# A change to a kernel

A Trainium2 kernel in raw Bass. Each change is traced through the code before it is run; then its result is given, and at the end why.

## The inputs

From the reference program:

~~~python
D_MODEL = 1024
BATCH = 1
SEQ = 256
DEPTH = 2
D_FF = 3 * D_MODEL
FFN_CONV = 3
N_BRANCH = 3
LRU_WIDTH = D_MODEL // 2
LRU_BLOCKS = 8
LRU_BLOCK_DIM = LRU_WIDTH // LRU_BLOCKS
LRU_CONV = 4
LRU_C = 8.0
DIFF_HEADS = 4
DIFF_HEAD_DIM = D_MODEL // 16
DIFF_WIDTH = DIFF_HEADS * 2 * DIFF_HEAD_DIM
ROT_DIM = DIFF_HEAD_DIM // 4
ROPE_THETA = 500000.0
Q_BLOCK = 128
RWKV_HEAD_DIM = 64
RWKV_WIDTH = D_MODEL // 2
RWKV_HEADS = RWKV_WIDTH // RWKV_HEAD_DIM
DECAY_LORA = 64
AAA_LORA = 64
GATE_LORA = 128
MV_LORA = 32
RWKV_COLS = 3 * RWKV_WIDTH + DECAY_LORA + AAA_LORA + GATE_LORA
NORM_EPS = 1e-6
SUBLN_EPS = 1e-5
GN_EPS = 64e-5
O_LX = N_BRANCH * D_MODEL
O_LY = O_LX + LRU_WIDTH
O_Q = O_LY + LRU_WIDTH
O_K = O_Q + DIFF_WIDTH
O_V = O_K + DIFF_WIDTH
O_RW = O_V + DIFF_WIDTH
IN_COLS = O_RW + RWKV_COLS
kernel_name = "hybrid_rglru_diffattn_rwkv7_adaln_block"
~~~

The reference program's inputs, by name, type and shape:

~~~text
x: float32 [1, 256, 1024]
c: float32 [1, 1024]
positions: int32 [1, 256]
w_mod: float32 [2, 1024, 6144]
b_mod: float32 [2, 6144]
norm1_g: float32 [2, 1024]
norm2_g: float32 [2, 1024]
final_g: float32 [1024]
w_in: float32 [2, 1024, 7424]
w_merge_a: float32 [2, 512, 1024]
w_merge_b: float32 [2, 512, 1024]
w_merge_c: float32 [2, 512, 1024]
w_out: float32 [2, 1024, 1024]
lru_conv_w: float32 [2, 4, 512]
lru_conv_b: float32 [2, 512]
lru_wa: float32 [2, 8, 64, 64]
lru_ba: float32 [2, 8, 64]
lru_wx: float32 [2, 8, 64, 64]
lru_bx: float32 [2, 8, 64]
lru_lambda: float32 [2, 512]
diff_lq1: float32 [2, 64]
diff_lk1: float32 [2, 64]
diff_lq2: float32 [2, 64]
diff_lk2: float32 [2, 64]
diff_subln_g: float32 [2, 128]
rwkv_mu: float32 [2, 1792]
rwkv_w0: float32 [2, 512]
rwkv_w2: float32 [2, 64, 512]
rwkv_a0: float32 [2, 512]
rwkv_a2: float32 [2, 64, 512]
rwkv_g2: float32 [2, 128, 512]
rwkv_kk: float32 [2, 512]
rwkv_ka: float32 [2, 512]
rwkv_rk: float32 [2, 8, 64]
rwkv_lnx_g: float32 [2, 512]
rwkv_lnx_b: float32 [2, 512]
rwkv_v0: float32 [1, 512]
rwkv_v1: float32 [1, 1024, 32]
rwkv_v2: float32 [1, 32, 512]
rwkv_vmu: float32 [1, 32]
ffn_up: float32 [2, 1024, 6144]
ffn_conv_w: float32 [2, 3, 6144]
ffn_conv_b: float32 [2, 6144]
ffn_down: float32 [2, 3072, 1024]
~~~

## The kernel

This version passes the check below. Parts that the changes do not touch are left out, as marked.

~~~python
import math
from contextlib import ExitStack
import numpy as np
import concourse.bass as bass
from concourse import mybir
ALU = mybir.AluOpType
ACT = mybir.ActivationFunctionType
F32 = mybir.dt.float32
F32R = mybir.dt.float32r
I32 = mybir.dt.int32
AX_X = mybir.AxisListType.X
P = 128
D = 1024
S = 256
L = 2
KT = D // P
W = 512
WT = W // P
# ... lines 19 to 21 left out
RW, LR, AT, GA, OU, UP, DN, PAIRS = 0, 7, 11, 17, 35, 39, 63, 75
# ... lines 23 to 25 left out
SLOTS = 4
PAIR = 2048
# ... lines 28 to 42 left out
WL, WG, WA, WX = 0, 512, 1024, 1536
# ... lines 44 to 116 left out
def trunk_kernel(nc, wmain, wmod, small, v1v2, params, consts, lqk, x_t, positions, y_t):
    ctx = ExitStack()
    with ctx:
        def sb(name, shape, dt=F32):
            return ctx.enter_context(nc.sbuf_tensor(name, shape, dt))
        def sem(name):
            return ctx.enter_context(nc.semaphore(name))
        X = sb("X", [P, KT, S])
        H = sb("H", [P, KT, S])
        at_h = nc.sbuf_base - KT * S * 4
        at_ring = nc.sbuf_base
        ring = sb("ring", [P, SLOTS, PAIR])
# ... lines 129 to 139 left out
        at_r = nc.sbuf_base
        R = sb("R", [P, 24, S])
# ... lines 142 to 149 left out
        E = sb("E", [P, WT, S])
# ... lines 151 to 155 left out
        TK = sb("TK", [P, 16, S])
        WH = nc.alloc_sbuf_tensor_at("WH", [P, 2, PAIR], F32R, offset=at_k)
        WLO = nc.alloc_sbuf_tensor_at("WLO", [P, 2, PAIR], F32R, offset=at_k + 16 * S * 4)
        HH = nc.alloc_sbuf_tensor_at("HH", [P, KT, S], F32R, offset=at_y)
        HL = nc.alloc_sbuf_tensor_at("HL", [P, KT, S], F32R, offset=at_tk + 8 * S * 4)
        GH = nc.alloc_sbuf_tensor_at("GH", [P, FT, S], F32R, offset=at_g)
        GL = nc.alloc_sbuf_tensor_at("GL", [P, FT, S], F32R, offset=at_r)
        OWR = nc.alloc_sbuf_tensor_at("OWR", [P, 2, PAIR], F32R, offset=at_r)
        OWT = nc.alloc_sbuf_tensor_at("OWT", [P, 2, PAIR], F32R, offset=at_tk)
        OWH = [OWR[:, 0, :], OWR[:, 1, :], OWT[:, 0, :], OWT[:, 1, :]]
# ... lines 166 to 171 stand in the diff
        HGL = nc.alloc_sbuf_tensor_at("HGL", [P, KT, S], F32R, offset=at_h)
        YH = nc.alloc_sbuf_tensor_at("YH", [P, WT, S], F32R, offset=at_r + 20 * S * 4)
        YAL = nc.alloc_sbuf_tensor_at("YAL", [P, WT, S], F32R, offset=at_y)
        YBL = nc.alloc_sbuf_tensor_at("YBL", [P, WT, S], F32R, offset=at_y + WT * S * 4)
        YCH = nc.alloc_sbuf_tensor_at("YCH", [P, WT, S], F32R, offset=at_kk)
        YCL = nc.alloc_sbuf_tensor_at("YCL", [P, WT, S], F32R, offset=at_ab)
# ... lines 178 to 187 left out
        ps = ctx.enter_context(nc.psum_tensor("ps", [P, 8, 512], F32))
# ... lines 189 to 192 left out
        ZX, XC, LRA, LRI = TK[:, 0:4, :], TK[:, 4:8, :], TK[:, 8:12, :], TK[:, 12:16, :]
# ... lines 194 to 227 left out
        def chunk_of(buf, l, x):
# ... lines 229 to 231 left out
            at = slice(2 * P * j, 2 * P * j + 2 * P)
            if kind == "merge":
                return buf[:, s, :].rearrange("p (m c) -> p m c", m=4)[:, :, at]
            two = buf[:, s:s + 2, :] if s < 3 else buf[:, 0:4:3, :]
            return two.rearrange("p s (m c) -> p s m c", m=2)[:, :, :, at]
        def chunk_high(x):
            flat_ = WC[:, x % 4, :] if x % 4 < 2 else WCG[:, x % 4 - 2, :]
# ... lines 239 to 244 stand in the diff
            return ps[:, b, :].rearrange("p (m s) -> p m s", s=CH)
        def by_chunk(ap, c):
# ... lines 247 to 255 left out
        def duo(b):
            return ps[:, b, :].rearrange("p (t s) -> p t s", t=2)
        s_w = [sem(f"pair_landed{i}") for i in range(SLOTS)]
# ... lines 259 to 263 left out
        pair_done = sem("pair_done")
# ... lines 265 to 269 left out
        h_pre, h_ready = sem("h_scaled"), sem("h_ready")
        step = sem("dve_step")
        astep = sem("act_step")
        lora_z, lora_t, lora_mm, lora_act = sem("lora_shifted"), sem("lora_activated"), sem("lora_products"), sem("lora_read")
        zv_up, zv_ready, vf_moved, v_ready = sem("value_lora_up"), sem("value_lora_shifted"), sem("v_first_moved"), sem("v_ready")
        kk_raw, kk_sq, kk_mm, kk_rt = sem("kk_raw"), sem("kk_squared"), sem("kk_summed"), sem("kk_rooted")
# ... lines 276 to 282 left out
        rot_mm, rope_mul, qk_ready = sem("rotated"), sem("rotated_read"), sem("qk_ready")
# ... lines 284 to 300 left out
        i_ready, s_masks = sem("identities_ready"), sem("masks_landed")
        hg_ready, hgl_ready = sem("gate_input_high_ready"), sem("gate_input_low_ready")
# ... lines 303 to 308 stand in the diff
        gn_inv = sem("norm_inverse_root")
        mg_ready, merged = sem("two_branches_merged"), sem("merged_ready")
# ... lines 311 to 315 left out
        n_step, n_astep = [0], [0]
        def tick(n):
            n[0] += 1
            return 1
        block = ctx.enter_context(nc.Block())
        @block.sync
        def _(sp):
# ... lines 323 to 327 left out
            sp.dma_start(ring[:, 0, :], wmain[0]).then_inc(s_w[0], 16)
            sp.dma_start(C[:, 0:2 * P], consts[:, 0:2 * P]).then_inc(s_par, 16)
            sp.dma_start(C[:, 2 * P:NC_], consts[:, AT_ROT:AT_ROT + NC_ - 2 * P]).then_inc(s_par, 16)
            sp.dma_start(E[:, 0:2, :].rearrange("p a b -> p (a b)"), lqk.partition_broadcast(P)).then_inc(s_par, 16)
            sp.dma_start(YA[:, 0, :].bitcast(I32), positions.partition_broadcast(P)).then_inc(s_par, 16)
            def pair(g):
                if g >= PAIRS and g < PAIRS + SLOTS:
                    sp.wait_ge(lo_ready, 2 * (g - UP - SLOTS + 1))
                elif g >= SLOTS:
                    sp.wait_ge(pair_done, g - SLOTS + 1)
                sp.dma_start(ring[:, g % SLOTS, :], wmain[row_of(g)]).then_inc(s_w[g % SLOTS], 16)
            for l in range(L):
# ... lines 340 to 347 left out
                for i in range(2):
                    for par in range(2):
                        at = WA + W * i
# ... lines 351 to 406 left out
        def _(act):
# ... lines 408 to 411 left out
            def squares(n, a=0, b=KT):
# ... lines 413 to 426 left out
                A(RT[:, :], ps[:, 4, 0:S], ACT.Ln, bias=sm[:, EPS6:EPS6 + 1], scale=1.0 / D).then_inc(astep, tick(n_astep))
                act.wait_ge(astep, n_astep[0])
                A(RT[:, :], RT[:, :], ACT.Exp, scale=-0.5).then_inc(x_rt, 1)
            def shifts(n, u):
                for m in range(KT):
# ... lines 432 to 434 left out
                    if n % 2:
                        if m == 0:
                            act.wait_ge(pair_done, PAIRS * (n // 2) + OU)
                        A(HH[:, m, :], H[:, m, :], ACT.Identity, bias=mod[:, u, m:m + 1]).then_inc(hh_ready, 1)
                    else:
                        A(H[:, m, :], H[:, m, :], ACT.Identity, bias=mod[:, u, m:m + 1]).then_inc(h_ready, 1)
            def evac(l, k, out, func=ACT.Identity, scale=1.0):
                g = PAIRS * l + k
                act.wait_ge(pair_done, g + 1)
                return A(out, duo(g % 4), func, scale=scale).then_inc(bank_free[g % 4], 1)
            for l in range(L):
                squares(2 * l)
                shifts(2 * l, 1 if l == 0 else 7)
                if l == 0:
                    act.wait_ge(pre_dve, 3)
                    A(sm[:, 24:28], sm[:, 24:28], ACT.Exp).then_inc(pre_act, 1)
                    A(sm[:, 40:48], sm[:, 40:48], ACT.Exp, scale=-1.0).then_inc(pre_act, 1)
                    act.wait_ge(pre_act, 3)
                    A(sm[:, 48:56], sm[:, 40:48], ACT.Ln, bias=sm[:, ONE1:ONE1 + 1]).then_inc(pre_act, 1)
# ... lines 454 to 460 left out
                A(YA[:, 1, :], YA[:, 1, :], ACT.Tanh, scale=0.5).then_inc(lora_t, 1)
                act.wait_ge(lora_t, 3 * l + 2)
                A(YA[:, 1, :], YA[:, 1, :], ACT.Copy, scale=0.5, bias=0.5).then_inc(lora_t, 1)
                evac(l, 3, G[:, 6:8, :])
                base = 10 * l
                for i, (dst, h) in enumerate(((LD, 0), (AB, 4))):
                    act.wait_ge(lora_mm, 3 * l + i + 1)
                    for j in range(4):
                        A(dst[:, j, :], duo(4 + 2 * i + j // 2)[:, j % 2, :], ACT.Tanh, scale=0.5,
                          bias=PH[:, l, h + j:h + j + 1]).then_inc(lora_act, 1)
                evac(l, 4, G[:, 8:10, :])
                evac(l, 5, G[:, 10:12, :])
# ... lines 473 to 478 stand in the diff
                    A(RT[0:32, :], ps[0:32, 6, 0:S], ACT.Copy).then_inc(zv_up, 1)
                    act.wait_ge(zv_up, 3)
# ... lines 481 to 503 stand in the diff
                    g = PAIRS * l + k
                    if j == 0:
                        for q in range(2 if kind == "gate" else 1):
                            act.wait_ge(s_w[(g + q) % 4], 16 * ((g + q) // 4 + 1))
                    if x >= 4:
                        act.wait_ge(chunk_done, NCHUNK * l + x - 3)
                    A(chunk_high(x), chunk_of(ring, l, x), ACT.Copy).then_inc(wh_ready, 1)
                def gate_out(u):
                    _, n, k, _ = UNITS[u]
                    g, r, half = PAIRS * l + k, min(n // 2, 1), n % 2
                    act.wait_ge(pair_done, g + 2)
                    if n >= 4:
                        act.wait_ge(mg_ready, 4 * l + 2 * half + 2)
                    for t, b in enumerate(unit_banks(u)):
# ... lines 518 to 524 left out
                def act_chunks(a, b):
                    for x in range(a, b):
                        weights_high(x)
                act.wait_ge(cc_ready, l + 1)
                act.wait_ge(kk_used, l + 1)
                A(sm[:, GF:GF + 12], sm[:, GF:GF + 12], ACT.Exp).then_inc(exps, 1)
                A(E[:, :, :], CUM, ACT.Exp).then_inc(exps, 1)
                A(LRI, CUM, ACT.Exp, scale=-1.0).then_inc(exps, 1)
                act.wait_ge(cm_ready, l + 1)
                A(LRA, LRA, ACT.Exp).then_inc(exps, 1)
                for k in range(AT, AT + 6):
                    if l and k == AT:
                        act.wait_ge(v_ready, 2)
# ... lines 538 to 543 stand in the diff
                for i in range(2):
                    for j in range(4):
# ... lines 546 to 551 stand in the diff
                act_chunks(4, 5)
                act.wait_ge(la_ready, 4 * (l + 1))
                A(E[:, :, :], LRA, ACT.Exp).then_inc(la_act, 1)
                A(ZX, LRA, ACT.Tanh).then_inc(la_act, 1)
                act_chunks(5, 6)
                act.wait_ge(lq_ready, l + 1)
                A(LRA, LRA, ACT.Sqrt, scale=-1.0).then_inc(lq_rt, 1)
                act_chunks(6, 8)
                for tt in range(2):
# ... lines 561 to 563 left out
                    for c in range(2):
                        for h in range(4):
                            A(sc[:, c, h, :], sc[:, c, h, :], ACT.Exp, scale=0.125, bias=sm[:, MX + 4 * c + h:MX + 4 * c + h + 1],
                              accum_out=sm[:, ls + 4 * c + h:ls + 4 * c + h + 1]).then_inc(p_exp, 1)
                    if tt == 0:
                        gate_out(0)
                        act_chunks(8, 9)
                        act.wait_ge(ya_ready, 4 * (l + 1))
                        act.wait_ge(qk_ready, 4 * (l + 1))
                        A(YH[:, :, :], YA[:, :, :], ACT.Copy).then_inc(yh_ready, 1)
                        act_chunks(9, 13)
                gate_out(1)
                act_chunks(13, 14)
                for n, (kt, qt) in enumerate(((0, 0), (0, 1), (1, 1))):
# ... lines 578 to 584 stand in the diff
                for n in range(2):
                    act.wait_ge(as_mm, 2 * l + n + 1)
                    A(E[:, 2 * n:2 * n + 2, :], duo(5 + n), ACT.Ln, scale=1.0 / P, bias=sm[:, EPS5:EPS5 + 1]).then_inc(astep, tick(n_astep))
                for n in range(2):
                    act.wait_ge(astep, n_astep[0] - 1 + n)
                    A(E[:, 2 * n:2 * n + 2, :], E[:, 2 * n:2 * n + 2, :], ACT.Exp, scale=-0.5).then_inc(as_rt, 1)
# ... lines 591 to 597 stand in the diff
                        act.wait_ge(ya_ready, 4 * (l + 1))
                        act.wait_ge(pt_mm, 3 * (l + 1))
                    A(tok(n // 2)[:, n % 2, :], ps[:, 4 + n % 4, :], ACT.Copy).then_inc(tk_ev, 1)
                act_chunks(17, 18)
                for tt in range(2):
                    act.wait_ge(w1_mm, 4 * l + 2 * tt + 2)
                    A(WY[:, tt, :], ps[:, 6 + tt, :], ACT.Copy).then_inc(w1_ev, 1)
                act.wait_ge(yb_ready, 2 * (l + 1))
                act.wait_ge(chunk_done, NCHUNK * l + 16)
                A(YH[:, :, :], YB[:, :, :], ACT.Copy).then_inc(yh_ready, 1)
                act_chunks(18, 22)
                gate_out(5)
                act_chunks(22, 27)
                for c in range(2):
                    act.wait_ge(zy_mm, 6 * l + 2)
                    A(by_chunk(KK, c), ps[:, 4 + c, :].rearrange("p (t j s) -> p t j s", t=2, s=CH), ACT.Copy).then_inc(zy_ev, 1)
                for tt in range(2):
                    act.wait_ge(zy_mm, 6 * l + 4 + 2 * tt)
                    A(WY[:, tt, :], ps[:, 6 + tt, :], ACT.Copy).then_inc(zy_ev, 1)
                act_chunks(27, 30)
                for c in range(2):
                    act.wait_ge(o_mm, 4 * (l + 1))
                    A(by_chunk(AB, c), ps[:, 6 + c, :].rearrange("p (t j s) -> p t j s", t=2, s=CH), ACT.Copy).then_inc(o_ev, 1)
                for b in range(2):
                    act.wait_ge(gn_c, 2 * l + b + 1)
                    A(E[:, 2 * b:2 * b + 2, :], AB[:, 2 * b:2 * b + 2, :], ACT.Square).then_inc(gn_sq, 1)
                act_chunks(30, 32)
                for b in range(2):
                    act.wait_ge(gn_mm, 4 * l + 3 + b)
                    A(E[:, 2 * b:2 * b + 2, :], duo(6 + b), ACT.Ln, scale=1.0 / 64, bias=sm[:, EPSG:EPSG + 1]).then_inc(gn_rt, 1)
                for b in range(2):
                    act.wait_ge(gn_rt, 2 * l + 1 + b)
                    A(E[:, 2 * b:2 * b + 2, :], E[:, 2 * b:2 * b + 2, :], ACT.Exp, scale=-0.5).then_inc(gn_inv, 1)
                act_chunks(32, 33)
                for b in range(2):
                    act.wait_ge(yc_ready, 2 * l + b + 1)
                    A(YCH[:, 2 * b:2 * b + 2, :], AB[:, 2 * b:2 * b + 2, :], ACT.Copy).then_inc(yh_ready, 1)
# ... lines 635 to 638 left out
                def out_high(j):
                    g = PAIRS * l + OU + j
                    act.wait_ge(s_w[g % 4], 16 * (g // 4 + 1))
                    A(OWH[j], ring[:, g % 4, :], ACT.Copy).then_inc(oh_ready, 1)
                def merged_high(k):
                    act.wait_ge(mt_mm, 4 * l + k + 1)
                    A(MH[:, 2 * k:2 * k + 2, :], duo(4 + k), ACT.Copy).then_inc(mh_ready, 1)
# ... lines 646 to 654 left out
                def high(i, n, early=False):
                    b = (g0 + n) % 4
                    act.wait_ge(s_w[b], i * 16 + 16 * ((g0 + n) // 4 + 1))
                    for h in range(2):
                        part = slice(h * D, h * D + D)
# ... lines 660 to 709 left out
        def _(dve):
            V = nc.vector
            def after():
                dve.wait_ge(step, n_step[0])
# ... lines 714 to 796 left out
            def mod_beside(n):
                for _ in range(n):
                    mod_block(beside[0])
                    beside[0] += 1
# ... lines 801 to 820 left out
            for l in range(L):
# ... lines 822 to 849 left out
                mod_beside(2)
# ... lines 851 to 855 left out
                V.tensor_tensor(cum4, cum4, along(mids, CH), ALU.subtract).then_inc(step, tick(n_step))
# ... lines 857 to 861 left out
                    V.tensor_scalar(BON[:, j, :], AB[:, j, :], -1.0, col(l, "ka", j), ALU.add, ALU.mult).then_inc(step, tick(n_step))
                after()
# ... lines 864 to 869 stand in the diff
                if l:
                    dve.wait_ge(vf_moved, 1)
# ... lines 872 to 876 left out
                if l:
                    dve.wait_ge(zv_up, 2)
                    zv, zd = RT[0:32, :], Acol
                    V.tensor_tensor(YB[0:32, 2, 1:S], zv[:, 0:S - 1], zv[:, 1:S], ALU.subtract).then_inc(step, tick(n_step))
# ... lines 881 to 884 left out
                    V.tensor_tensor(VF, VF, V_, ALU.subtract).then_inc(step, tick(n_step))
                    dve.wait_ge(zv_up, 7)
                    V.tensor_scalar(E[:, :, :], E[:, :, :], 0.5, 0.5, ALU.mult, ALU.add).then_inc(step, tick(n_step))
                    after()
# ... lines 889 to 909 stand in the diff
                V.tensor_tensor(K_, K_, LRI, ALU.mult).then_inc(feat, 1)
                after()
# ... lines 912 to 924 stand in the diff
                                                   ALU.mult, ALU.add)
                        if d == 3:
                            i.then_inc(xc_ready, 1)
                        else:
                            i.then_inc(step, tick(n_step))
                for b in range(4):
# ... lines 931 to 937 stand in the diff
                    after()
                    dve.wait_ge(rope_mul, 4 * l + b + 1)
                    V.tensor_tensor(qk, qk, tmp, ALU.add).then_inc(qk_ready, 1)
                    if b == 0:
                        dve.wait_ge(lora_act, 10 * (l + 1))
                        dve.wait_ge(bon_ready, 2 * (l + 1))
                        for j in range(4):
                            V.scalar_tensor_tensor(BON[:, j, :], BON[:, j, :], col(l, "lnb", j), GG[:, j, :], ALU.add, ALU.mult).then_inc(gg_ready, 1)
# ... lines 946 to 952 stand in the diff
                    V.tensor_tensor(chunk_of(RLO, l, x), chunk_of(ring, l, x), chunk_high(x).bitcast(F32), ALU.subtract).then_inc(wl_ready, 1)
                def gated(p):
# ... lines 955 to 958 left out
                    dve.wait_ge(pair_done, g + 1)
                    for b in unit_banks(v):
                        dve.wait_ge(bank_free[b], EMPTIED[gv][b] + 1)
                    for t, b in enumerate(unit_banks(u)):
# ... lines 963 to 970 left out
                def dve_chunks(a, b):
                    for x in range(a, b):
                        u = ENDS.get(x - 3)
                        if u in (3, 4, 6):
                            gated(UNITS[u][1])
                        weights_low(x)
                def branch_low(n, out, y, high):
                    dve.wait_ge(yh_ready, 4 * l + n + 1)
                    V.tensor_tensor(out, y, high.bitcast(F32), ALU.subtract).then_inc(yl_ready, 1)
                def read_scores(tt):
                    sc = S0 if tt == 0 else S1
                    for n, (t, c, h0, nh) in enumerate(SCORES):
# ... lines 983 to 990 left out
                        else:
                            V.tensor_tensor(sc[:, c, h0:h0 + 2, :], duo(b), over(C[:, NEG0:NEG0 + 2 * P], 2), ALU.add).then_inc(sc_read, 1)
# ... lines 993 to 999 left out
                def weights(tt):
# ... lines 1001 to 1003 left out
                    V.reciprocal(sm[:, ls:ls + 8], sm[:, ls:ls + 8]).then_inc(step, tick(n_step))
# ... lines 1005 to 1008 left out
                        V.tensor_scalar(sc[:, 0, h, :], sc[:, 0, h, :], sm[:, ls + h:ls + h + 1], None, ALU.mult).then_inc(step, tick(n_step))
                    after()
# ... lines 1011 to 1023 stand in the diff
                    dve.wait_ge(lr_act, 8 * l + j + 1)
                    V.tensor_scalar(LRA[:, j, :], LRA[:, j, :], 1.0, sm[:, N8 + 4 * l + j:N8 + 4 * l + j + 1], ALU.add, ALU.mult).then_inc(la_ready, 1)
# ... lines 1026 to 1029 left out
                V.tensor_tensor(LRA, E[:, :, :], E[:, :, :], ALU.mult).then_inc(step, tick(n_step))
                after()
                V.scalar_tensor_tensor(LRA, LRA, 1.0, ZX, ALU.add, ALU.mult).then_inc(lq_ready, 1)
                dve_chunks(5, 6)
                dve.wait_ge(lq_rt, l + 1)
                V.scalar_tensor_tensor(LRI, LRA, 0.5, XC, ALU.mult, ALU.mult).then_inc(step, tick(n_step))
                dve_chunks(6, 7)
                after()
                for j in range(4):
                    V.tensor_tensor_scan(ZX[:, j, :], E[:, j, :], LRI[:, j, :], 0.0, ALU.mult, ALU.add).then_inc(step, tick(n_step))
                after()
                for k in (LR + 2, LR + 3):
                    g = PAIRS * l + k
                    dve.wait_ge(bank_free[g % 4], EMPTIED[g][g % 4] + 1)
                for j in range(4):
                    V.tensor_tensor(YA[:, j, :], YA[:, j, :], ZX[:, j, :], ALU.mult).then_inc(ya_ready, 1)
                dve_chunks(7, 8)
                read_scores(1)
                dve_chunks(10, 11)
                weights(0)
                dve_chunks(11, 12)
# ... lines 1051 to 1063 stand in the diff
                    m = over(every_other(small_mask(mask), odd), 8)
                    return V.tensor_tensor(E[:, at, :].rearrange("p (j n) -> p j n", j=8), every_other(src, odd), m, ALU.mult)
                dve.wait_ge(s_masks, 64)
                base = NSTEP * l
                mm0 = SOLVED[-1] * l
                for n, (kind, par, v, b) in enumerate(STEPS):
# ... lines 1070 to 1072 left out
                    elif kind == "n":
                        V.tensor_tensor(Nm[:, par], oct(b), over(small_mask(M_LOW), 8), ALU.mult).then_inc(t_ev, 1)
                    elif kind == "nt":
                        blocks_of_two(par, oct(b), M_U1, 1).then_inc(t_ev, 1)
                        if par:
# ... lines 1078 to 1082 left out
                            for p2 in range(2):
                                for at, T_, odd in ((p2, TTm[:, p2], 1), (2 + p2, Tm[:, p2], 0)):
                                    if at >= 2:
                                        dve.wait_ge(step, n_step[0] - 1 + p2)
                                    V.tensor_tensor(every_other(T_, odd), every_other(T_, odd),
                                                    E[:, at, :].rearrange("p (j n) -> p j n", j=8), ALU.add).then_inc(t_init, 1)
# ... lines 1089 to 1178 left out
                def low(i, n):
                    b = (g0 + n) % 4
                    for h in range(2):
                        part = slice(h * D, h * D + D)
# ... lines 1183 to 1210 left out
                def product(i, q):
                    dve.wait_ge(gl_done, i * 4 + (FT * l + q + 1))
                    dve.wait_ge(bank_free[(g0 + q) % 4], conv_read(i, q))
                    V.tensor_tensor(TP[:, q % 2, :], UB[:, q % 2, 0, :], UB[:, q % 2, 1, :], ALU.mult).then_inc(g_prod, 1)
# ... lines 1215 to 1253 left out
        def _(pe):
            MM = nc.tensor.matmul
# ... lines 1256 to 1278 left out
            def landed(g):
                pe.wait_ge(s_w[g % 4], 16 * (g // 4 + 1))
            def emptied(g, b):
                if EMPTIED[g][b]:
                    pe.wait_ge(bank_free[b], EMPTIED[g][b])
            def w_of(g, m, k, n=KT):
                return ring[:, g % 4, (m * n + k) * P:(m * n + k + 1) * P]
            def passes(out, w_high, w_low, n, high, low, start, stop):
                at = slice(n * P, (n + 1) * P)
                MM(out, w_high[:, at], high, start=start, stop=False, skip_group_check=True)
                MM(out, w_high[:, at], low, start=False, stop=False, skip_group_check=True)
                return MM(out, w_low[:, at], high, start=False, stop=stop, skip_group_check=True)
            def product(l, k, rhs, wait_h=None):
                g = PAIRS * l + k
                landed(g)
                emptied(g, g % 4)
                for m in range(2):
                    for i in range(KT):
                        if wait_h is not None and m == 0:
# ... lines 1298 to 1303 stand in the diff
                    pe.wait_ge(c_ready, 1)
                    mod_direct(3)
# ... lines 1306 to 1314 left out
                product(l, 0, H, wait_h=8 * l)
# ... lines 1316 to 1322 left out
                for i in range(2):
# ... lines 1324 to 1327 left out
                    last.then_inc(lora_mm, 1)
                product(l, 4, H)
                product(l, 5, H)
                pe.wait_ge(lora_act, 10 * l + 4)
                for j in range(4):
                    last = MM(duo(4 + j // 2)[:, j % 2, :], SW[:, WG + j * P:WG + (j + 1) * P], YA[:, 1, :], start=True, stop=True)
                last.then_inc(lora_mm, 1)
                product(l, 6, H)
                pe.wait_ge(lora_act, 10 * l + 8)
                mod_sum(6 * l + 2)
                if l:
                    pe.wait_ge(s_v12, 32)
                    pe.wait_ge(lora_act, 10 * l + 8)
# ... lines 1341 to 1363 stand in the diff
                    pe.wait_ge(zv_up, 7)
                pe.wait_ge(mod_ready, 6 * l + 3)
                for b in range(2):
# ... lines 1367 to 1379 stand in the diff
                for i in range(2):
                    for h in range(2):
                        pe.wait_ge(xc_ready, 4 * l + 2 * h + 2)
                        pe.wait_ge(rope_mul, 4 * l + 2 * i + h + 1)
                        for j in (2 * h, 2 * h + 1):
                            last = MM(duo((4 if i == 0 else 6) + h)[:, j % 2, :], SW[:, WA + W * i + j * P:WA + W * i + (j + 1) * P],
                                      XC[:, j, :], start=True, stop=True)
                        last.then_inc(lr_mm, 1)
                for t in range(2):
                    g = PAIRS * l + AT + 4 + t
# ... lines 1390 to 1397 left out
                def token_unit(u):
# ... lines 1399 to 1403 left out
                    for k in range(nk):
# ... lines 1405 to 1407 left out
                        if kind == "gate":
                            pe.wait_ge(hgl_ready, 2 * l + k // 4 + 1)
                            high, low = (HG0 if k < 4 else HG1)[:, k % 4, :], HGL[:, k, :]
                        else:
                            pe.wait_ge(yl_ready, 4 * l + (n // 2 + 1 if n < 4 else 3 + k // 2))
                            high, low = ((YH, YAL), (YH, YBL), (YCH, YCL))[n // 2]
                            high, low = high[:, k, :], low[:, k, :]
                        at = slice(k % 2 * P, k % 2 * P + P)
# ... lines 1416 to 1567 left out
                def read_part(tt, m, tokm, first, done):
                    for j in range(4):
                        for par in range(2):
                            h = 2 * j + par
                            at = slice((4 * tt + j) * 64, (4 * tt + j + 1) * 64)
# ... lines 1573 to 1664 left out
                def up_first():
                    b = g0 % 4
                    pe.wait_ge(bank_free[b], EMPTIED[g0][b])
                    for m in range(2):
                        pe.wait_ge(lo_ready, 2 * MLP * l + m + 1)
                        for k in range(KT):
                            pe.wait_ge(hh_ready, KT * l + k + 1)
                            at = slice((m * KT + k) * P, (m * KT + k + 1) * P)
                            for w in (WH, WLO):
                                MM(ps[:, b, m * S:(m + 1) * S], w[:, 0, at], HH[:, k, :], start=(m == 0 and k == 0 and w is WH), stop=False,
                                   skip_group_check=True)
                    for m in range(2):
                        for k in range(KT):
                            pe.wait_ge(hl_ready, KT * l + k + 1)
                            at = slice((m * KT + k) * P, (m * KT + k + 1) * P)
                            last = MM(ps[:, b, m * S:(m + 1) * S], WH[:, 0, at], HL[:, k, :], start=False, stop=(k == KT - 1),
                                      skip_group_check=True)
# ... lines 1682 to 1697 left out
                def down(i, q, first=False, tail=False):
# ... lines 1699 to 1702 left out
                    for m in range(2):
                        pe.wait_ge(lo_ready, i * 8 + (2 * (MLP * l + FT + q) + m + 1))
                        for k in range(KT):
                            if first and q == 0 and m == 0:
                                pe.wait_ge(g_ready, FT * l + k + 1)
                            at = k if first else bass.ds(i * 8 + k, 1)
# ... lines 1709 to 1809 left out
~~~

## The check

Each version is built for the chip and then run in the instruction-level simulator with its race detector on. The run must end, and the outputs must be finite and agree with the reference within bounds. A version can fail by a data race, a semaphore race, a deadlock, NaN or inf, wrong values, a read of memory that it has not written, or a refusal by the build. The simulator fills memory that was never written with NaN and refuses most reads of bytes that still belong to an earlier tile.

## Change 1, to the kernel above

~~~diff
--- before.py
+++ after.py
@@ -166,6 +166,7 @@
         MH, ML = GL[:, 16:24, :], GH[:, 16:24, :]
         RLO = nc.alloc_sbuf_tensor_at("RLO", [P, SLOTS, PAIR], F32R, offset=at_ring)
         WC = sb("WC", [P, 2, D], F32R)
+        WCR = nc.alloc_sbuf_tensor_at("WCR", [P, 2, D], F32R, offset=at_r + 16 * S * 4)
         WCG = nc.alloc_sbuf_tensor_at("WCG", [P, 2, D], F32R, offset=at_g + 16 * S * 4)
         HG0 = nc.alloc_sbuf_tensor_at("HG0", [P, 4, S], F32R, offset=at_sw)
         HG1 = sb("HG1", [P, 4, S], F32R)
@@ -239,6 +240,8 @@
             if UNITS[CHUNKS[x][0]][0] == "merge":
                 return flat_.rearrange("p (m c) -> p m c", m=4)
             return flat_.rearrange("p (s m c) -> p s m c", s=2, m=2)
+        def half_high(y):
+            return WC[:, y % 2, :] if y % 4 < 2 else WCR[:, y % 2, :]
         def gate_cols(r, t, half):
             return G[:, 8 * r + 4 * t + 2 * half:8 * r + 4 * t + 2 * half + 2, :].rearrange("p a b -> p (a b)")
         def oct(b):
@@ -303,6 +306,8 @@
         wh_ready, wl_ready, chunk_done = sem("chunk_high_ready"), sem("chunk_low_ready"), sem("chunk_high_used")
         yh_ready, yl_ready = sem("branch_high_ready"), sem("branch_low_ready")
         mt_mm = sem("merged_turned")
+        ph_ready, pl_ready, p_half = sem("half_pair_high_ready"), sem("half_pair_low_ready"), sem("first_half_pair_done")
+        kk_max = sem("kk_sum_bounded")
         gg_ready, gn_kk = sem("norm_gains_gated"), sem("centred_gated")
         c_ready = sem("c_activated")
         x_tile, out_half = sem("residual_first_tile"), sem("out_first_tile")
@@ -473,6 +478,21 @@
                 act.wait_ge(lora_mm, 3 * l + 3)
                 for b in range(2):
                     A(GG[:, 2 * b:2 * b + 2, :], duo(4 + b), ACT.Copy).then_inc(lora_act, 1)
+                act.wait_ge(h_ready, 8 * (l + 1))
+                A(HG0[:, :, :], H[:, 0:4, :], ACT.Copy).then_inc(hg_ready, 1)
+                A(HG1[:, :, :], H[:, 4:8, :], ACT.Copy).then_inc(hg_ready, 1)
+                def half_pairs_high(a, b):
+                    for y in range(a, b):
+                        k, m = LR + y // 2, y % 2
+                        g = PAIRS * l + k
+                        if m == 0:
+                            act.wait_ge(s_w[g % 4], 16 * (g // 4 + 1))
+                        if y >= 4 and m == 0:
+                            act.wait_ge(p_half, (GA - LR) * l + k - 2 - LR + 1)
+                        elif y >= 4:
+                            act.wait_ge(pair_done, g - 2 + 1)
+                        A(half_high(y), ring[:, g % 4, m * D:m * D + D], ACT.Copy).then_inc(ph_ready, 1)
+                half_pairs_high(0, 4)
                 evac(l, 6, G[:, 12:14, :])
                 if l:
                     act.wait_ge(zv_up, 1)
@@ -481,23 +501,23 @@
                     for j in range(4):
                         A(E[:, j, :], duo(6 + j // 2)[:, j % 2, :], ACT.Tanh, scale=0.5,
                           bias=PH[:, l, 8 + j:9 + j]).then_inc(zv_up, 1)
-                for k in (LR, LR + 1):
-                    evac(l, k, ZX[:, 2 * (k - LR):2 * (k - LR) + 2, :])
+                evac(l, LR, ZX[:, 0:2, :])
+                half_pairs_high(4, 6)
                 act.wait_ge(kk_raw, 4 * l + 4)
                 if l:
                     act.wait_ge(v_ready, 2)
                 A(E[:, :, :], KK[:, :, :], ACT.Square).then_inc(kk_sq, 1)
-                act.wait_ge(kk_mm, l + 1)
+                evac(l, LR + 1, ZX[:, 2:4, :])
+                half_pairs_high(6, 8)
                 for b in range(2):
-                    A(E[:, 2 * b:2 * b + 2, :], duo(4 + b), ACT.Sqrt).then_inc(kk_rt, 1)
+                    act.wait_ge(kk_max, 2 * l + b + 1)
+                    A(E[:, 2 * b:2 * b + 2, :], E[:, 2 * b:2 * b + 2, :], ACT.Ln).then_inc(astep, tick(n_astep))
+                for b in range(2):
+                    act.wait_ge(astep, n_astep[0] - 1 + b)
+                    A(E[:, 2 * b:2 * b + 2, :], E[:, 2 * b:2 * b + 2, :], ACT.Exp, scale=-0.5).then_inc(kk_rt, 1)
                 for k in (LR + 2, LR + 3):
-                    if k == LR + 2:
-                        act.wait_ge(lora_mm, 3 * l + 3)
                     evac(l, k, YA[:, 2 * (k - LR) - 4:2 * (k - LR) - 2, :], ACT.Gelu_apprx_tanh)
-                act.wait_ge(lora_mm, 3 * (l + 1))
-                act.wait_ge(h_ready, 8 * (l + 1))
-                A(HG0[:, :, :], H[:, 0:4, :], ACT.Copy).then_inc(hg_ready, 1)
-                A(HG1[:, :, :], H[:, 4:8, :], ACT.Copy).then_inc(hg_ready, 1)
+                    half_pairs_high(2 * (k - LR) + 4, 2 * (k - LR) + 6)
                 def weights_high(x):
                     u, j = CHUNKS[x]
                     kind, _, k, _ = UNITS[u]
@@ -538,6 +558,8 @@
                     g = PAIRS * l + k
                     act.wait_ge(pair_done, g + 1)
                     A(R[:, 2 * (k - AT):2 * (k - AT) + 2, :], duo(g % 4), ACT.Identity).then_inc(bank_free[g % 4], 1)
+                    if k < AT + 4:
+                        half_pairs_high(2 * (k + 2 - LR), 2 * (k + 3 - LR))
                     if k == AT + 4:
                         act.wait_ge(feat, 4 * (l + 1))
                         act_chunks(0, 4)
@@ -546,6 +568,7 @@
                         act.wait_ge(lr_mm, 4 * l + 2 * i + j // 2 + 1)
                         A((LRA if i == 0 else LRI)[:, j, :], duo((4 if i == 0 else 6) + j // 2)[:, j % 2, :], ACT.Tanh, scale=0.5,
                           bias=PH[:, l, 12 + 4 * i + j:13 + 4 * i + j]).then_inc(lr_act, 1)
+                act.wait_ge(qk_ready, 4 * (l + 1))
                 for t in range(2):
                     act.wait_ge(avt_mm, 2 * l + t + 1)
                     A(AVT[:, t, :], ps[:, 4 + t, :], ACT.Copy).then_inc(avt_ev, 1)
@@ -578,7 +601,7 @@
                     act.wait_ge(pt_mm, 3 * l + n + 1)
                     A(PT[:, kt, :, qt * P:(qt + 1) * P], quad(4 + n), ACT.Copy).then_inc(pt_ev, 1)
                 gate_out(2)
-                act_chunks(14, 15)
+                act_chunks(14, 16)
                 for n, b in enumerate((7, 4)):
                     act.wait_ge(ao_mm, 2 * l + n + 1)
                     A(E[:, 2 * n:2 * n + 2, :], duo(b), ACT.Square).then_inc(ao_sq, 1)
@@ -591,7 +614,7 @@
                 act.wait_ge(s_masks, 64)
                 A(TTm.rearrange("p g m s -> p (g m) s"), over(small_mask(M_ID), 16), ACT.Copy).then_inc(i_ready, 1)
                 A(Tm.rearrange("p g m s -> p (g m) s"), over(small_mask(M_ID), 16), ACT.Copy).then_inc(i_ready, 1)
-                act_chunks(15, 17)
+                act_chunks(16, 17)
                 for n in range(8):
                     act.wait_ge(tk_mm, 8 * l + n + 1)
                     if n == 0:
@@ -864,6 +887,21 @@
                 V.scalar_tensor_tensor(K_, BON[:, :, :], 1.0, K_, ALU.add, ALU.mult).then_inc(step, tick(n_step))
                 after()
                 mod_beside(2)
+                def half_pairs_low(a, b):
+                    for y in range(a, b):
+                        s = (PAIRS * l + LR + y // 2) % 4
+                        part = slice(y % 2 * D, y % 2 * D + D)
+                        dve.wait_ge(ph_ready, 2 * (GA - LR) * l + y + 1)
+                        V.tensor_tensor(RLO[:, s, part], ring[:, s, part], half_high(y).bitcast(F32), ALU.subtract).then_inc(pl_ready, 1)
+                half_pairs_low(0, 2)
+                dve.wait_ge(pair_done, PAIRS * l + LR)
+                if l:
+                    dve.wait_ge(zv_up, 1)
+                for i, high in enumerate((HG0, HG1)):
+                    dve.wait_ge(hg_ready, 2 * l + i + 1)
+                    V.tensor_tensor(HGL[:, 4 * i:4 * i + 4, :], H[:, 4 * i:4 * i + 4, :], high[:, :, :].bitcast(F32),
+                                    ALU.subtract).then_inc(hgl_ready, 1)
+                half_pairs_low(2, 4)
                 for k in (5, 6):
                     g = PAIRS * l + k
                     dve.wait_ge(bank_free[g % 4], EMPTIED[g][g % 4] + 1)
@@ -889,21 +927,25 @@
                     V.tensor_tensor(E[:, :, :], E[:, :, :], VF, ALU.mult).then_inc(v_ready, 1)
                     dve.wait_ge(v_ready, 1)
                     V.tensor_tensor(V_, V_, E[:, :, :], ALU.add).then_inc(v_ready, 1)
+                half_pairs_low(4, 6)
                 mod_beside(2)
+                half_pairs_low(6, 7)
+                dve.wait_ge(kk_mm, l + 1)
+                for b in range(2):
+                    V.tensor_scalar(E[:, 2 * b:2 * b + 2, :], duo(4 + b), 1e-24, None, ALU.max).then_inc(kk_max, 1)
+                half_pairs_low(7, 8)
                 dve.wait_ge(kk_rt, 2 * (l + 1))
-                V.tensor_scalar(E[:, :, :], E[:, :, :], 1e-12, None, ALU.max).then_inc(step, tick(n_step))
-                after()
-                V.reciprocal(E[:, :, :], E[:, :, :]).then_inc(step, tick(n_step))
-                after()
                 V.tensor_tensor(KK[:, :, :], KK[:, :, :], E[:, :, :], ALU.mult).then_inc(kk_used, 1)
                 V.tensor_tensor(LRA, CUM, LD, ALU.subtract).then_inc(cm_ready, 1)
                 dve.wait_ge(kk_used, l + 1)
                 V.tensor_tensor(AB[:, :, :], AB[:, :, :], KK[:, :, :], ALU.mult).then_inc(step, tick(n_step))
+                half_pairs_low(8, 10)
                 if l:
                     dve.wait_ge(v_ready, 2)
                 dve.wait_ge(bon_mm, l + 1)
                 for b in range(2):
                     V.tensor_tensor(BON[:, 2 * b:2 * b + 2, :], duo(6 + b), V_[:, 2 * b:2 * b + 2, :], ALU.mult).then_inc(bon_ready, 1)
+                half_pairs_low(10, 12)
                 dve.wait_ge(exps, 4 * l + 2)
                 V.tensor_tensor(R_, R_, E[:, :, :], ALU.mult).then_inc(feat, 1)
                 dve.wait_ge(exps, 4 * l + 3)
@@ -912,13 +954,15 @@
                 V.tensor_tensor(AB[:, :, :], AB[:, :, :], LRI, ALU.mult).then_inc(feat, 1)
                 dve.wait_ge(exps, 4 * l + 4)
                 V.scalar_tensor_tensor(KK[:, :, :], KK[:, :, :], -1.0, LRA, ALU.mult, ALU.mult).then_inc(feat, 1)
-                mod_beside(2)
+                half_pairs_low(12, 14)
                 for k in (LR, LR + 1):
                     g = PAIRS * l + k
                     dve.wait_ge(bank_free[g % 4], EMPTIED[g][g % 4] + 1)
                 for j in range(4):
                     V.tensor_scalar(XC[:, j, :], ZX[:, j, :], col(l, "cw", 12 + j), col(l, "cb", j), ALU.mult, ALU.add).then_inc(step, tick(n_step))
                 for d in (1, 2, 3):
+                    if d == 3:
+                        half_pairs_low(14, 16)
                     after()
                     for j in range(4):
                         i = V.scalar_tensor_tensor(XC[:, j, d:S], ZX[:, j, 0:S - d], col(l, "cw", 4 * (3 - d) + j), XC[:, j, d:S],
@@ -931,7 +975,9 @@
                     g = PAIRS * l + AT + b
                     dve.wait_ge(bank_free[g % 4], EMPTIED[g][g % 4] + 1)
                     dve.wait_ge(rot_mm, 4 * l + b + 1)
-                    tmp = R[:, 16 + 2 * b:18 + 2 * b, :]
+                    tmp = R[:, 12 + 2 * (b % 2):14 + 2 * (b % 2), :]
+                    if b >= 2:
+                        dve.wait_ge(qk_ready, 4 * l + b - 1)
                     qk = QK[:, 2 * b:2 * b + 2, :]
                     V.tensor_tensor(tmp, duo(4 + b), over(SIN[:, :], 2), ALU.mult).then_inc(rope_mul, 1)
                     V.tensor_tensor(qk, qk, over(COS[:, :], 2), ALU.mult).then_inc(step, tick(n_step))
@@ -946,7 +992,9 @@
                         dve.wait_ge(gg_ready, 8 * l + 4)
                         for j in range(4):
                             V.tensor_scalar(GG[:, j, :], GG[:, j, :], col(l, "lng", j), None, ALU.mult).then_inc(gg_ready, 1)
-                    elif b < 3:
+                    if 0 < b < 3:
+                        half_pairs_low(14 + 2 * b, 16 + 2 * b)
+                    if b:
                         mod_beside(2)
                 def weights_low(x):
                     dve.wait_ge(wh_ready, NCHUNK * l + x + 1)
@@ -1011,13 +1059,7 @@
                     for h in range(4):
                         V.scalar_tensor_tensor(sc[:, 0, h, :], sc[:, 1, h, :], sm[:, ls + 4 + h:ls + 5 + h], sc[:, 0, h, :],
                                                ALU.mult, ALU.add).then_inc(p_ready, 1)
-                dve_chunks(0, 2)
-                dve.wait_ge(pair_done, PAIRS * l + GA)
-                for i, high in enumerate((HG0, HG1)):
-                    dve.wait_ge(hg_ready, 2 * l + i + 1)
-                    V.tensor_tensor(HGL[:, 4 * i:4 * i + 4, :], H[:, 4 * i:4 * i + 4, :], high[:, :, :].bitcast(F32),
-                                    ALU.subtract).then_inc(hgl_ready, 1)
-                dve_chunks(2, 4)
+                dve_chunks(0, 4)
                 read_scores(0)
                 dve_chunks(4, 5)
                 for j in range(4):
@@ -1051,13 +1093,13 @@
                 branch_low(0, YAL[:, :, :], YA[:, :, :], YH[:, :, :])
                 dve_chunks(12, 13)
                 weights(1)
-                dve_chunks(13, 15)
+                dve_chunks(13, 16)
                 for n, b in enumerate((7, 4)):
                     dve.wait_ge(as_rt, 2 * l + n + 1)
                     e = E[:, 2 * n:2 * n + 2, :]
                     V.scalar_tensor_tensor(YB[:, 2 * n:2 * n + 2, :], duo(b), sm[:, SUBG + l:SUBG + l + 1], e,
                                            ALU.mult, ALU.mult).then_inc(yb_ready, 1)
-                dve_chunks(15, 17)
+                dve_chunks(16, 17)
                 mod_vector(6 * l + 3)
                 dve_chunks(17, 18)
                 def blocks_of_two(at, src, mask, odd):
@@ -1298,6 +1340,32 @@
                             pe.wait_ge(h_ready, wait_h + i + 1)
                         last = MM(ps[:, g % 4, m * S:(m + 1) * S], w_of(g, m, i), rhs[:, i, :], start=(i == 0), stop=(i == KT - 1))
                 last.then_inc(pair_done, 1)
+            def product_split(l, k):
+                g = PAIRS * l + k
+                emptied(g, g % 4)
+                y0 = 2 * (k - LR)
+                for m in range(2):
+                    pe.wait_ge(pl_ready, 2 * (GA - LR) * l + y0 + m + 1)
+                    out, wh, wl = ps[:, g % 4, m * S:(m + 1) * S], half_high(y0 + m), RLO[:, g % 4, m * D:m * D + D]
+                    for i in range(KT):
+                        high, low = (HG0 if i < 4 else HG1)[:, i % 4, :], HGL[:, i, :]
+                        if k == LR:
+                            at = slice(i * P, (i + 1) * P)
+                            pe.wait_ge(hg_ready, 2 * l + i // 4 + 1)
+                            MM(out, wh[:, at], high, start=(m == 0 and i == 0), stop=False, skip_group_check=True)
+                            MM(out, wl[:, at], high, start=False, stop=False, skip_group_check=True)
+                        else:
+                            last = passes(out, wh, wl, i, high, low, i == 0, i == KT - 1)
+                    if k > LR:
+                        last.then_inc((p_half, pair_done)[m], 1)
+                if k > LR:
+                    return
+                for m in range(2):
+                    for i in range(KT):
+                        pe.wait_ge(hgl_ready, 2 * l + i // 4 + 1)
+                        last = MM(ps[:, g % 4, m * S:(m + 1) * S], half_high(y0 + m)[:, i * P:(i + 1) * P], HGL[:, i, :], start=False,
+                                  stop=(i == KT - 1), skip_group_check=True)
+                    last.then_inc((p_half, pair_done)[m], 1)
             pe.wait_ge(bd_zero, 6)
             for l in range(L):
                 if l == 0:
@@ -1341,23 +1409,23 @@
                     for i in range(KT):
                         last = MM(ps[0:32, 6, 0:S], V1[:, i, :], H[:, i, :], start=(i == 0), stop=(i == KT - 1))
                     last.then_inc(zv_up, 1)
-                    product(l, LR, H)
+                    product_split(l, LR)
                     pe.wait_ge(zv_ready, 1)
                     pe.wait_ge(mod_ready, 9)
                     for j in range(4):
                         last = MM(duo(6 + j // 2)[:, j % 2, :], V2[0:32, j * P:(j + 1) * P], YB[0:32, 2, :], start=True, stop=True)
                     last.then_inc(zv_up, 1)
-                    product(l, LR + 1, H)
+                    product_split(l, LR + 1)
                 else:
-                    product(l, LR, H)
-                    product(l, LR + 1, H)
+                    product_split(l, LR)
+                    product_split(l, LR + 1)
                 pe.wait_ge(kk_sq, l + 1)
                 pe.wait_ge(lora_act, 10 * l + 10)
                 for b in range(2):
                     last = MM(ps[:, 4 + b, :], mat(BLOCKS), E[:, 2 * b:2 * b + 2, :], start=True, stop=True)
                 last.then_inc(kk_mm, 1)
-                product(l, LR + 2, H)
-                product(l, LR + 3, H)
+                product_split(l, LR + 2)
+                product_split(l, LR + 3)
                 pe.wait_ge(rk_ready, 4 * (l + 1))
                 pe.wait_ge(lora_act, 10 * l + 8)
                 if l:
@@ -1367,13 +1435,13 @@
                     last = MM(ps[:, 6 + b, :], mat(BLOCKS), BON[:, 2 * b:2 * b + 2, :], start=True, stop=True)
                 last.then_inc(bon_mm, 1)
                 for k in range(AT, GA):
-                    product(l, k, H)
+                    product_split(l, k)
                     b = k - AT - 1
                     if 0 <= b < 4:
                         g = PAIRS * l + AT + b
                         pe.wait_ge(bank_free[g % 4], EMPTIED[g][g % 4] + 1)
                         if b < 2:
-                            pe.wait_ge(kk_rt, 2 * (l + 1))
+                            pe.wait_ge(kk_max, 2 * (l + 1))
                         else:
                             pe.wait_ge(bon_ready, 2 * (l + 1))
                         MM(ps[:, 4 + b, :], mat(ROT), QK[:, 2 * b:2 * b + 2, :], start=True, stop=True).then_inc(rot_mm, 1)
~~~

### Trace

1. The hunks, in order.
- `WCR`, a [P,2,D] F32R alias at `at_r + 16*S*4`.
- `half_high`, alternating WC and WCR.
- Semaphores `ph_ready`, `pl_ready`, `p_half`, `kk_max`.
- ACT: HG0/HG1 copies move early, and `half_pairs_high` calls appear. The kk root becomes Ln then Exp. A `qk_ready` wait precedes AVT. Chunk 15 moves earlier.
- DVE: `half_pairs_low` calls, early HGL, a `kk_max` floor, rope `tmp` at R[12:16], one `mod_beside(2)` moved later, and chunk regrouping.
- PE: `product_split` for pairs 7 to 16, and a rotation wait on `kk_max`.

2. Size of WCR. It takes 2·1024·4 = 8192 bytes from tile 16 of R, and a tile is 1024 bytes, so it fills R[16:24] and ends at R's end. The AT evacuations write R[2(k-11)], at most R[10:12]. Rope tmp formerly stood in 16:24 and now stands in 12:16. No memory growth results. YH is R[20:24], the same bytes as WCR[:,1]. Its first writer follows `gate_out(0)`, which waits for gate pairs to finish, and PE runs those after pair 16. The Trainium skill says matmuls complete in program order, so WCR is dead by then.

3. Coverage of y. ACT does 0-4, 4-6, 6-8, then k=9 gives 8-10 and k=10 gives 10-12. In the AT loop k=11 gives 12-14, k=12 gives 14-16, k=13 gives 16-18 and k=14 gives 18-20. DVE does 0-2, 2-4, 4-6, 6, 7, 8-10, 10-12, 12-14, 14-16, then b=1 16-18 and b=2 18-20. Both sum to 20, matching `2 * (GA - LR)`.

4. Reuse of the high halves. Does y=4 (pair 9, m=0, WC[0]) overwrite y=0 too soon? The wait is `p_half` ≥ 10l+1, the first increment, given by pair 7. y=5 waits `pair_done` ≥ 8, all pairs through 7. y=18 (pair 16, WCR[0]) waits `p_half` ≥ 10l+8, pair 14's. y=19 waits `pair_done` ≥ 15. DVE's reads of the old half precede `pl_ready`, which PE awaited. Layer 1's y=0..3 follow `lora_mm` 6, behind all layer 0 matmuls. Chunks 0 to 3 start after pair 15 (y=16,17, the last WC user) is done; pair 16 uses WCR. Closed.

5. In-place low halves. DVE overwrites ring slot g%4 through RLO. ACT has read it (`ph_ready`), and it had landed, because ACT awaited `s_w` at m=0. SP reloads the slot only at `pair_done` for that pair, which split pairs increment once, from m=1. Closed.

6. HGL lies on H. Who still reads H? Products 0 to 6 do, closed by `dve.wait_ge(pair_done, PAIRS * l + LR)`. The layer 1 V1 product comes after pair 6 on PE and is closed by `zv_up` ≥ 1. The ACT copies close by `hg_ready` 2l+i+1. Every later shown product uses HG and HGL. HG0 covers SW columns 0 to 1023 (WL and WG); `lora_mm` 3l+3 precedes it, and that is the third increment of the layer. The two removed `lora_mm` waits before Gelu and HG are covered by the same earlier wait.

7. PSUM groups. For pair 7 only m=0,i=0 starts, clearing the bank. The m=1 columns then find clear bits and overwrite. The Trainium skill gives this as one of two valid idioms for groups sharing a bank. The low passes add later. For k>7 the m=0 group is finished before m=1 starts; clearing bits does not change data. Operands are F32R on both sides, [P,128] against [P,256], from SBUF. Closed.

8. Deadlock around pair 7. ACT copies y 0..3 before `evac(l, 6)`; pair 8 lands once `pair_done` reaches 5. DVE forms y 0,1, waits for pair 6 and `zv_up` 1, makes HGL and then y 2,3. PE's V1 product needs neither HGL nor split weights, so it can run. `mod_sum(6l+2)` before it has left-out waits, though the DVE mod blocks before it keep their place. Pair 7 then has its inputs, V2 follows, and ACT and DVE finish the value path.

9. Middle trips. Square needs `kk_raw` and, in layer 1, `v_ready` 2. PE sums kk after pair 8, whose lows 2,3 are ready. y=6 needs pair 8's half, y=7 needs `pair_done` 9; neither needs `kk_max`. DVE then floors E, ACT does Ln and Exp, and DVE continues. Pair 11's lows need ACT after evac 9, and pair 10's lows came earlier. Before the feat steps y 10,11 need only pair 10. y 14,15 need evac 12 and pair 12, prepared earlier. In the rope loop b=1 needs the rotation after pair 13, then prepares pair 15. b=2 needs the one after pair 14, then prepares 16. b=3 needs pair 15. No cycle appears.

10. kk values. max(sum,1e-24)^-0.5 equals 1/max(norm,1e-12), and 1e-24 is a normal fp32, so Ln is finite. `astep` waits n-1 and n fit the two ticks. E is overwritten only after `kk_mm`, and rotations into banks 4 and 5 wait `kk_max`, whose instructions are the new readers. DVE's later read of E waits both `kk_rt`. The removed `after()` calls belonged to the removed max and reciprocal; KK's raw writes reach DVE through `kk_raw`, `kk_sq` and the kk chain.

11. Rope tmp. b=0 and b=2 share R[12:14]; b=2 waits `qk_ready` 4l+1, and b=3 waits 4l+2. AVT's address is left out, but ACT now awaits `qk_ready` 4(l+1) before writing it. That wait needs nothing ACT does later: `lr_mm` and the AT evacuations are already past.

12. Mod blocks. One `mod_beside(2)` leaves the spot before the convolution and another appears at b=3, since `elif b < 3` became `if b`. The total is equal. Whether the mod loads depend on the old place is left out.

13. Chunk 15. ACT awaits 12 chunks done, and DVE takes x=15 before `as_rt`. ACT does not need DVE's result for Ln and Exp of the attention norm in the shown lines. UNITS and PE's interleave are left out, so this stays a small remainder.

14. Forecast: no shown fault. The riskiest new access is the in-place HGL write over H, closed by the `pair_done` and `zv_up` waits. Remaining doubt sits in unseen aliases of R[12:24] and the mod-load queue.

Verdict before the run: it passes the check (chance of passing: 77 in 100).

### Result

The version passed the check. It also gave the right result on a Trainium2 chip.

## Why change 1 passed

A near version failed with a data race:

~~~text
RaceCondition: Single-core race (core 0)
WRITE(WC) without proper synchronization with prior op READ(WC) which is DVE instruction #183, but this WRITE is only synchronized with DVE instructions through #177.
Prior Instruction I-2495 : DVE TensorTensor wait:S[half_pair_high_ready]>=19 out=[dt.float32r@RLO_57_set:[[8192, 128], [1, 1024]]] in=[dt.float32@ring_set:[[8192, 128], [1, 1024]], dt.float32@WC_set:[[2048, 128], [1, 1024]]] op=AluOpType.subtract  update:S[half_pair_low_ready]++1
[cut]
~~~

From that version to this one:

~~~diff
--- before.py
+++ after.py
@@ -242,5 +242,5 @@
             return flat_.rearrange("p (s m c) -> p s m c", s=2, m=2)
         def half_high(y):
-            return WCR[:, y % 2, :] if y % 4 < 2 else WC[:, y % 2, :]
+            return WC[:, y % 2, :] if y % 4 < 2 else WCR[:, y % 2, :]
         def gate_cols(r, t, half):
             return G[:, 8 * r + 4 * t + 2 * half:8 * r + 4 * t + 2 * half + 2, :].rearrange("p a b -> p (a b)")
~~~

The easiest place to break is the handover of `WC` from the half pairs to the chunks. ACT runs `act_chunks(0, 4)` at `k == AT + 4`, once `pair_done` covers pair 15. For `x < 4`, `weights_high` has no `chunk_done` wait, and chunks 0 and 1 write `WC`. So the last half pairs, y=18 and y=19 of pair 16, must not be in `WC`.

The line `return WC[:, y % 2, :] if y % 4 < 2 else WCR[:, y % 2, :]` ensures this. 18 and 19 leave 2 and 3 modulo 4, so both go to `WCR`. The last `WC` users are y=16 and y=17. PE awaited their `pl_ready` before finishing pair 15, so ACT's wait on that pair also covers DVE's reads.

The near version swapped the two buffers. Its message names a DVE read of `WC` that waits for `half_pair_high_ready` >=19, which is y=18 in layer 0. The writer is cut off; it is likely ACT's chunk 0. At that point ACT knew DVE only through #177, because nothing made it wait for pair 16.

The rule, from the message and the code, is that a write must be ordered after every earlier read of the same bytes. The near version was not run on a chip. Its overwrite could spoil pair 16's low half, and its high half before PE reads it.

The trace in hindsight. The forecast was right. Step 4 decided it: chunks 0 to 3 start after pair 15 is done, y=16 and y=17 are the last in `WC`, and pair 16 uses `WCR`. Step 14 ranked the `HGL` write over `H` as the riskiest access, while the near version broke at the handover in step 4. Steps 8, 11, 12 and 13 rested partly on left-out lines: `mod_sum` waits, the address of `AVT`, the mod loads, and `UNITS` with PE's interleave. The pass settles these doubts for the check, and the chip gave the right result.

To carry over. When a rotating set of staging buffers is handed to a next user that starts without a reuse wait, work out which buffer the last entries occupy, and check that the waits the next user has passed cover every reader of each buffer it writes.
